# Two-layer trunk with long convolution, grouped attention, routed experts and normalization

A Trainium2 kernel in raw Bass, and a series of changes to it. Each change is traced through the code, then its result is given.

The kernel runs a `Fori(0, DEPTH)` loop on PE, ACT, DVE, the pool queue and the sync queue, and orders them by hand-written semaphores. The sync queue streams weight blocks into a ring of six slots, while the pool queue loads the smaller parameters and tables and clears `qm`. PE writes matmul results and transposes into eight PSUM banks, which ACT and DVE read out for the filter, attention, normalization and routing stages. The expert part handles sixteen experts as eight pairs: each pair runs one block of 64 positions per expert counted on the `main` semaphores, and up to three overflow blocks counted on `ovf`. An overflow block that is not needed is replaced by `skip`, which adds the same counts, so that every run advances each `ovf` semaphore by a fixed amount.

## The inputs

The reference program's inputs, by name, type and shape:

~~~text
x: float32 [1, 256, 1024]
c: float32 [1, 1024]
norm1_g: float32 [2, 1024]
norm2_g: float32 [2, 1024]
w_ada: float32 [2, 1024, 6144]
b_ada: float32 [2, 6144]
w_in: float32 [2, 1024, 6656]
w_sc: float32 [2, 3, 2304]
b_sc: float32 [2, 2304]
hf_w1: float32 [2, 33, 64]
hf_b1: float32 [2, 64]
hf_w2: float32 [2, 64, 64]
hf_b2: float32 [2, 64]
hf_w3: float32 [2, 64, 64]
hf_b3: float32 [2, 64]
hf_w4: float32 [2, 64, 1536]
hf_freq: float32 [2, 64]
hy_bias: float32 [2, 768]
w_br_h: float32 [2, 768, 1024]
w_br_a: float32 [2, 256, 1024]
w_out: float32 [2, 1024, 1024]
router_w: float32 [1024, 16]
router_bias: float32 [16]
moe_w1: float32 [2, 16, 1024, 512]
moe_w3: float32 [2, 16, 1024, 512]
moe_w2: float32 [2, 16, 512, 1024]
final_g: float32 [1024]
~~~

## The kernel

This version passes the check below. Parts that the changes do not touch are left out, as marked.

~~~python
from contextlib import ExitStack
import numpy as np
import concourse.bass as bass
from concourse import mybir
F32 = mybir.dt.float32
I32 = mybir.dt.int32
ALU = mybir.AluOpType
ACT = mybir.ActivationFunctionType
AX = mybir.AxisListType
P = 128
D = 1024
SEQ = 256
DEPTH = 2
NT = SEQ // P
ND = D // P
HY = 768
NH_CH = HY // P
NSC = 3 * NH_CH
EMB = 33
FFN = 64
HD = 64
HALF = HD // 2
GROUPS = 3
HPG = 4
HEADS = GROUPS * HPG
GW = HPG * HD
RADIUS = 64
DILATION = (1, 4, 16)
NE = 16
NG = 4
EPG = NE // NG
FE = 512
NF = FE // P
EPS = 1e-6
NEG = -1e30
CAP = 64
EXTRA = SEQ // CAP - 1
PAIRS = NE // 2
W = 512
HW2 = HY // 2
SCALE = HD ** -0.5
N_ADA = 6 * D // W
IN_A = 9
N_HEAD = N_ADA + IN_A + 7 + 2
BPP = 6
N_BLOCKS = N_HEAD + BPP * PAIRS
RING = 6
PER_SLOT = N_BLOCKS // RING
assert N_BLOCKS % RING == 0 and N_HEAD % RING == 0
C_ID = 0
C_CT = C_ID + P
C_ST = C_CT + NT * SEQ
C_IC = C_ST + NT * SEQ
C_IS = C_IC + NT * SEQ
C_COS = C_IS + NT * SEQ
C_SIN = C_COS + SEQ
C_MASK = C_SIN + 2 * SEQ
C_TRI = C_MASK + (NT + 2) * SEQ
C_ONE = C_TRI + P
C_IOTA = C_ONE + P
C_DESC = C_IOTA + CAP
C_ALL = C_DESC + NE
R_N1 = 0
R_N2 = R_N1 + ND
R_WSC = R_N2 + ND
R_BSC = R_WSC + 3 * NSC
R_HYB = R_BSC + NSC
R_ALL = R_HYB + NH_CH
INV2PI = float(np.float32(1.0 / (2.0 * np.pi)))
MAGIC = 1.5 * 2.0 ** 23
N_START = 6
N_SMALL = 16
N_CHAIN = 130
TWOPI_HI = 6.28125
TWOPI_LO = float(2.0 * np.pi - 6.28125)
PI_SAFE = 3.1415925
def constants():
# ... lines 78 to 96 left out
    tab[:, C_COS:C_COS + SEQ] = np.tile(np.cos(ang), (P // HALF, 1))
    tab[:, C_SIN:C_SIN + SEQ] = -np.tile(np.sin(ang), (P // HALF, 1))
    tab[:, C_SIN + SEQ:C_SIN + 2 * SEQ] = np.tile(np.sin(ang), (P // HALF, 1))
# ... lines 100 to 121 left out
def trunk_kernel(nc, t, out):
    with ExitStack() as ctx:
        def sb(name, shape, dt=F32):
            return ctx.enter_context(nc.sbuf_tensor(name, shape, dt))
        def sem(name):
            return ctx.enter_context(nc.semaphore(name))
# ... lines 128 to 136 left out
        KX = sb("KX", [P, HY])
# ... lines 138 to 161 left out
        AREA = 6656
        area = sb("area", [P, AREA])
        cut = [0]
        def region(size):
            a = area[:, cut[0]:cut[0] + size]
            cut[0] += size
            assert cut[0] <= AREA, cut[0]
            return a
# ... lines 170 to 213 left out
        bank = [ctx.enter_context(nc.psum_tensor(f"bank{i}", [P, 512], F32)) for i in range(8)]
# ... lines 215 to 225 left out
        def mask(g, qt):
            c = C_MASK + (qt if g == 0 else NT + g - 1) * SEQ
            return cst[:, c:c + SEQ]
# ... lines 229 to 288 left out
        p_br = sem("p_br")
        v_br = sem("v_br")
        p_mt = sem("p_mt")
        a_mt = sem("a_mt")
        p_wo = sem("p_wo")
        v_wo = sem("v_wo")
        p_lg = sem("p_lg")
        a_lg = sem("a_lg")
        v_oh = sem("v_oh")
        p_pos = sem("p_pos")
        v_rt = sem("v_rt")
        v_layer = sem("v_layer")
        v_fin = sem("v_fin")
        def block_sems(tag):
            return {n: sem(f"{n}_{tag}") for n in (
                "v_sel", "p_selT", "p_hg", "a_selT", "a_hg", "v_hg", "p_up", "a_sil", "v_act", "p_actT", "a_actT",
                "p_down", "a_yS", "v_yS", "p_sc", "v_acc")}
        def skip(eng, signals, at, times):
            for name, k in signals.items():
                at.wait_before(eng, name)
                eng.sem_inc(at.s[name], times * k)
        main = block_sems("m")
        ovf = block_sems("x")
        PE_SIGNALS = {"p_selT": 1, "p_hg": 2, "p_up": 1, "p_actT": 1, "p_down": 2, "p_sc": 4}
        ACT_SIGNALS = {"a_selT": 1, "a_hg": 1, "a_sil": 1, "a_actT": 1, "a_yS": 1}
        DVE_SIGNALS = {"v_sel": 1, "v_hg": 1, "v_act": 1, "v_yS": 1, "v_acc": 4}
        SIGNALS = {**PE_SIGNALS, **ACT_SIGNALS, **DVE_SIGNALS}
        class At:
            def __init__(self, sems, n):
                self.s, self.n = sems, n
            def wait(self, eng, name, k=None):
                k = SIGNALS[name] if k is None else k
                eng.wait_ge(self.s[name], self.n * SIGNALS[name] + k)
            def wait_before(self, eng, name):
                eng.wait_ge(self.s[name], self.n * SIGNALS[name])
        s_settled = sem("s_settled")
        def settle(eng):
            eng.sem_inc(s_settled, 1)
        block = ctx.enter_context(nc.Block())
        @block.sync
        def _(sp):
            sp.sem_inc(slots_free, RING)
            with sp.Fori(0, DEPTH) as L:
                def load(n, dst, src):
                    sp.wait_ge(slots_free, L * N_BLOCKS + (n + 1))
                    sp.dma_start(dst, src).then_inc(slot_in[n % RING], 16)
                n = 0
                for b in range(N_ADA):
                    load(n, ring[n % RING][:, :].rearrange("p (k f) -> p k f", f=W),
                         t["w_ada"][L, :, b * W:(b + 1) * W].rearrange("(k p) f -> p k f", p=P))
                    n += 1
                order = [("in", b) for b in range(IN_A)] + [("in", 9), ("brh", 0), ("in", 10), ("brh", 1),
                                                          ("in", 11), ("in", 12), ("bra", 0), ("out", 0), ("out", 1)]
                for kind, b in order:
                    if kind == "bra":
                        load(n, ring[n % RING][:, 0:2 * D].rearrange("p (k f) -> p k f", f=D),
                             t["w_br_a"][L, :, :].rearrange("(k p) f -> p k f", p=P))
                    elif kind == "brh":
                        load(n, ring[n % RING][:, 0:NH_CH * W].rearrange("p (k f) -> p k f", f=W),
                             t["w_br_h"][L, :, b * W:(b + 1) * W].rearrange("(k p) f -> p k f", p=P))
                    else:
                        src = t["w_in"] if kind == "in" else t["w_out"]
                        load(n, ring[n % RING][:, :].rearrange("p (k f) -> p k f", f=W),
                             src[L, :, b * W:(b + 1) * W].rearrange("(k p) f -> p k f", p=P))
                    n += 1
                assert n == N_HEAD
                with sp.Fori(0, PAIRS) as pr:
                    for j in range(BPP):
                        name = ("moe_w1", "moe_w3", "moe_w2")[j // 2]
                        f = FE if j < 4 else D
                        sp.wait_ge(slots_free, L * N_BLOCKS + pr * BPP + (N_HEAD + j + 1))
                        sp.dma_start(ring[j][:, :].rearrange("p (k f) -> p k f", f=f),
                                     t[name][L, pr * 2 + j % 2, :, :].rearrange("(k p) f -> p k f", p=P))\
                          .then_inc(slot_in[j], 16)
        @block.gpsimd
        def _(pool):
            with pool.Fori(0, DEPTH) as L:
                pool.wait_ge(v_layer, L)
                loads = [
                    (vrow[R_N1:R_N1 + ND, :], t["norm1_g"][L, :].rearrange("(k p) -> k p", p=P)),
                    (vrow[R_N2:R_N2 + ND, :], t["norm2_g"][L, :].rearrange("(k p) -> k p", p=P)),
                    (vrow[R_WSC:R_BSC, :], t["w_sc"][L, :, :].rearrange("j (k p) -> (j k) p", p=P)),
                    (vrow[R_BSC:R_HYB, :], t["b_sc"][L, :].rearrange("(k p) -> k p", p=P)),
                    (vrow[R_HYB:R_ALL, :], t["hy_bias"][L, :].rearrange("(k p) -> k p", p=P)),
                    (brow[:, :], t["b_ada"][L, :].rearrange("(k p) -> k p", p=P)),
                    (hrow[0:1, :], t["hf_b1"][L, :].rearrange("(a n) -> a n", a=1)),
                    (hrow[1:2, :], t["hf_b2"][L, :].rearrange("(a n) -> a n", a=1)),
                    (hrow[2:3, :], t["hf_b3"][L, :].rearrange("(a n) -> a n", a=1)),
                    (hrow[3:4, :], t["hf_freq"][L, :].rearrange("(a n) -> a n", a=1)),
                    (hw1[:, :], t["hf_w1"][L, :, :]),
                    (hw2[:, :], t["hf_w2"][L, :, :]),
                    (hw3[:, :], t["hf_w3"][L, :, :]),
                    (hw4, t["hf_w4"][L, :, :]),
                    (zpos[0:EMB, :], t["zpos"]),
                    (decay, t["decay"]),
                ]
                assert len(loads) == N_SMALL
                for dst, src in loads:
                    pool.dma_start(dst, src).then_inc(s_small, 16)
                for n, g in ((2, g1b), (5, g2b)):
                    pool.dma_start(g[:, :], t["b_ada"][L, n * D:(n + 1) * D].rearrange("(a n) -> a n", a=1)
                                   .to_broadcast([P, D])).then_inc(s_gbias, 16)
                pool.wait_ge(a_ks, (L + 1) * 8)
                pool.wait_ge(v_kx, (L + 1) * 2)
                pool.wait_ge(p_tr, L * 8 + 4)
                settle(pool)
                pool.memset(qm, 0.0).then_inc(g_qm, 1)
            pool.wait_ge(s_out, 16 * NT)
        @block.tensor
        def _(pe):
            def mm(dst, lhsT, rhs, start, stop):
                return pe.matmul(dst, lhsT, rhs, start=start, stop=stop, skip_group_check=True)
            pe.wait_ge(s_start, 16 * N_START)
            pe.transpose(bank[0][:, 0:ND], crow, ident[0:ND, 0:ND]).then_inc(p_c, 1)
            pe.wait_ge(v_c, 2)
            def free_after(done, value, n=1):
                pe.wait_ge(done, value)
                pe.sem_inc(slots_free, n)
            with pe.Fori(0, DEPTH) as L:
                def landed(n):
                    pe.wait_ge(slot_in[n % RING], (L * PER_SLOT + (n // RING + 1)) * 16)
                    return ring[n % RING]
                pe.wait_ge(s_small, (L + 1) * (16 * N_SMALL))
                pe.wait_ge(v_layer, L)
                pe.transpose(bank[6][:, 0:R_ALL], vrow[0:R_ALL, :], ident[0:R_ALL, 0:R_ALL])
                pe.transpose(bank[6][:, P:P + 6 * ND], brow[:, :], ident[0:6 * ND, 0:6 * ND])
                pe.transpose(bank[6][0:FFN, 2 * P:2 * P + 4], hrow[:, :], ident[0:4, 0:4]).then_inc(p_vec, 1)
                pe.wait_ge(v_vec, (L + 1) * 3)
                settle(pe)
                mm(bank[7][0:FFN, 0:SEQ], hw1[:, :], zpos[0:EMB, :], True, True).then_inc(p_fil, 1)
                for s, w in ((1, hw2), (2, hw3)):
                    pe.wait_ge(a_fh, L * 3 + s)
                    settle(pe)
                    mm(bank[7][0:FFN, 0:SEQ], w[:, :], fh[0:FFN, :], True, True).then_inc(p_fil, 1)
                pe.wait_ge(a_fh, (L + 1) * 3)
                u = 0
                for b in range(2):
                    for lt in range(NT):
                        for n in range(2):
                            if u >= 4:
                                pe.wait_ge(v_kt, L * 10 + u - 3)
                            mm(bank[u % 4][:, 0:HW2], fh[0:FFN, lt * P:(lt + 1) * P],
                               hw4[:, b * HY + n * HW2:b * HY + (n + 1) * HW2], True, True).then_inc(p_kt, 1)
                            u += 1
                pe.wait_ge(v_kt, (L + 1) * 10)
                u = 0
                for b, tab in ((0, ctab), (1, stab)):
                    for m in range(2):
                        for n in range(2):
                            if u >= 4:
                                pe.wait_ge(a_ks, L * 8 + u - 3)
                            for lt in range(NT):
                                last = mm(bank[u % 4][:, 0:HW2], tab[:, lt, m * P:(m + 1) * P],
                                          decay[:, b, lt, n * HW2:(n + 1) * HW2], lt == 0, lt == NT - 1)
# ... lines 443 to 475 left out
                def transposes_to_h(q):
                    pe.wait_ge(v_xn, L * 2 + q + 1)
                    for k in range(ND):
                        for tt in range(NT):
                            last = pe.transpose(bank[k // 2][:, (k % 2) * SEQ + tt * P:(k % 2) * SEQ + (tt + 1) * P],
                                                xn[:, tt, k * P:(k + 1) * P], ident)
                        if k % 2:
                            last.then_inc(p_tr, 1)
# ... lines 484 to 537 left out
                def attend(h):
                    pe.wait_ge(a_p, L * HEADS + h + 1)
                    if h >= 2:
                        pe.wait_ge(a_pt, L * HEADS + h - 1)
                    for qt in range(NT):
                        for kt in range(NT):
                            last = pe.transpose(bank[2 + h % 2][:, kt * SEQ + qt * P:kt * SEQ + (qt + 1) * P],
                                                sm[:, qt, kt * P:(kt + 1) * P], ident)
                    last.then_inc(p_pt, 1)
                def values(h):
                    pe.wait_ge(a_pt, L * HEADS + h + 1)
                    for qt in range(NT):
                        for kt in range(NT):
                            last = mm(bank[4 + 2 * qt + h // 8][:, (h % 8) * HD:(h % 8 + 1) * HD],
                                      pT[:, kt, qt * P:(qt + 1) * P], vv[:, kt, h * HD:(h + 1) * HD],
                                      kt == 0, kt == NT - 1)
                    last.then_inc(p_o, 1)
# ... lines 555 to 611 left out
                def branch(q, w, src, ks, o):
                    if q >= 1:
                        pe.wait_ge(v_br, L * 8 + 2 * q)
                    for tt in range(NT):
                        for k in range(ks):
                            last = mm(bank[2 + tt][:, :], src[:, k, tt * P:(tt + 1) * P], w[:, k, o:o + W],
                                      k == 0, k == ks - 1)
                        last.then_inc(p_br, 1)
# ... lines 620 to 641 left out
                    for tt in range(NT):
                        for k in range(ND):
                            last = mm(bank[2 * n + tt][:, :], mT[:, k, tt * P:(tt + 1) * P], w[:, k, :],
                                      k == 0, k == ND - 1)
                        last.then_inc(p_wo, 1)
                    free_after(p_wo, L * 4 + 2 * n + 2)
                pe.wait_ge(v_wo, (L + 1) * 4)
                transposes_to_h(1)
                pe.wait_ge(v_hT, (L + 1) * 8)
                for tt in range(NT):
                    for k in range(ND):
                        last = mm(bank[4][:, tt * NE:(tt + 1) * NE], hT[:, k, tt * P:(tt + 1) * P], router[:, k, :],
                                  k == 0, k == ND - 1)
                last.then_inc(p_lg, 1)
                pe.wait_ge(v_oh, L + 1)
                mm(bank[5][:, 0:NE], tri, rb[oh][:, 0, :], True, True)
                mm(bank[5][:, NE:2 * NE], ones, rb[oh][:, 0, :], True, False)
                mm(bank[5][:, NE:2 * NE], tri, rb[oh][:, 1, :], False, True)
                mm(bank[5][:, 2 * NE:3 * NE], ones, rb[oh][:, 0, :], True, False)
                mm(bank[5][:, 2 * NE:3 * NE], ones, rb[oh][:, 1, :], False, True).then_inc(p_pos, 1)
                pe.wait_ge(v_rt, L + 1)
                settle(pe)
                def expert_block(at, free):
                    at.wait(pe, "v_sel")
                    at.wait_before(pe, "v_acc")
                    for tt in range(NT):
                        last = pe.transpose(bank[4][:, tt * P:(tt + 1) * P], selg[:, tt, :], ident)
                    last.then_inc(at.s["p_selT"], 1)
                    for k in range(ND):
                        for tt in range(NT):
                            last = mm(bank[2 + k // 4][:, (k % 4) * P:(k % 4 + 1) * P], xn[:, tt, k * P:(k + 1) * P],
                                      sel[:, tt, :], tt == 0, tt == NT - 1)
                        if k % 4 == 3:
                            last.then_inc(at.s["p_hg"], 1)
                    at.wait(pe, "a_hg")
                    at.wait(pe, "v_hg")
                    for which in range(2):
                        for k in range(ND):
                            for e in range(2):
                                w = ring[2 * which + e][:, :].rearrange("p (k f) -> p k f", f=FE)
                                last = mm(bank[which][CAP * e:CAP * (e + 1), :], hg[:, k, CAP * e:CAP * (e + 1)],
                                          w[:, k, :], k == 0, k == ND - 1)
                        if which == 1:
                            last.then_inc(at.s["p_up"], 1)
                    if free:
                        at.wait(pe, "p_up")
                        pe.sem_inc(slots_free, 4)
                    at.wait(pe, "v_act")
                    for f in range(NF):
                        last = pe.transpose(bank[5][:, f * P:(f + 1) * P], act[:, f * P:(f + 1) * P], ident)
                    last.then_inc(at.s["p_actT"], 1)
                    at.wait(pe, "a_actT")
                    for n in range(2):
                        for f in range(NF):
                            for e in range(2):
                                w = ring[4 + e][:, :].rearrange("p (k f) -> p k f", f=D)
                                last = mm(bank[6 + n][CAP * e:CAP * (e + 1), :], actT[:, f, CAP * e:CAP * (e + 1)],
                                          w[:, f, n * W:(n + 1) * W], f == 0, f == NF - 1)
                        last.then_inc(at.s["p_down"], 1)
                    if free:
                        at.wait(pe, "p_down")
                        pe.sem_inc(slots_free, 2)
                    at.wait(pe, "a_yS")
                    at.wait(pe, "v_yS")
                    at.wait(pe, "a_selT")
                    for tt in range(NT):
                        for n in range(2):
                            mm(bank[2 + 2 * tt + n][:, :], selT[:, tt * P:(tt + 1) * P], yS[:, n * W:(n + 1) * W],
                               True, True).then_inc(at.s["p_sc"], 1)
                with pe.Fori(0, PAIRS) as pr:
                    n = pe.value_load(cnt_i[0:1, bass.ds(pr, 1)], min_val=0, max_val=SEQ)
                    for j in range(BPP):
                        pe.wait_ge(slot_in[j], (L * PER_SLOT + pr + (N_HEAD // RING + 1)) * 16)
                    run = L * PAIRS + pr
                    At(ovf, run * EXTRA).wait_before(pe, "v_acc")
                    with pe.If(n <= CAP):
                        expert_block(At(main, run), True)
                        skip(pe, PE_SIGNALS, At(ovf, run * EXTRA), EXTRA)
                    with pe.Else():
                        expert_block(At(main, run), False)
                        with pe.Fori(0, EXTRA) as b:
                            with pe.If(n > b * CAP + CAP):
                                At(main, run).wait(pe, "v_acc")
                                expert_block(At(ovf, run * EXTRA + b), False)
                            with pe.Else():
                                skip(pe, PE_SIGNALS, At(ovf, run * EXTRA + b), 1)
                        At(ovf, run * EXTRA + (EXTRA - 1)).wait(pe, "p_sc")
                        pe.sem_inc(slots_free, BPP)
        @block.scalar
        def _(sc):
            starts = [
                (cst[:, :], t["cst"]),
                (crow, t["c"][0, :].rearrange("(k p) -> k p", p=P)),
                (router[:, :, :], t["router_w"].rearrange("(k p) e -> p k e", p=P)),
                (rbias[:, :], t["router_bias"].rearrange("(a n) -> a n", a=1).to_broadcast([P, NE])),
                (x[:, 0, :], t["x"][0, 0:P, :]),
                (x[:, 1, :], t["x"][0, P:2 * P, :]),
            ]
            assert len(starts) == N_START
            for dst, src in starts:
                sc.dma_start(dst, src).then_inc(s_start, 16)
            sc.wait_ge(p_c, 1)
            sc.activation(stat[:, 0, 0:ND], bank[0][:, 0:ND], ACT.Sigmoid).then_inc(a_c, 1)
            sc.wait_ge(s_start, 16 * N_START)
            with sc.Fori(0, DEPTH) as L:
                for s in range(3):
                    sc.wait_ge(v_fu, L * 3 + s + 1)
                    sc.activation(fh[0:FFN, :], fu[0:FFN, :], ACT.Sin).then_inc(a_fh, 1)
                u = 0
                for dst in (Kr, Ks):
                    for m in range(2):
                        for n in range(2):
                            sc.wait_ge(p_ks, L * 9 + u + 1)
                            sc.activation(dst[:, m, n * HW2:(n + 1) * HW2], bank[u % 4][:, 0:HW2], ACT.Copy)\
                              .then_inc(a_ks, 1)
                            u += 1
                def squares(q):
                    for tt in range(NT):
                        last = sc.activation(xn[:, tt, :], x[:, tt, :], ACT.Square, scale=D ** -0.5,
                                             accum_out=ss[:, tt:tt + 1])
                    last.then_inc(a_chain, 1)
                    sc.wait_ge(a_chain, L * 2 + q + 1)
                    sc.activation(rs[:, :], ss[:, :], ACT.Sqrt, bias=eps[:, :]).then_inc(a_sq, 1)
                sc.wait_ge(p_kt, (L + 1) * 8)
                sc.wait_ge(v_layer, L)
                squares(0)
                for c in range(NSC):
                    sc.wait_ge(p_u, L * NSC + c + 1)
                    if c >= 2 * NH_CH + 1:
                        sc.wait_ge(v_u, L * NSC + c)
                    dst = x0T[:, c, :] if c < NH_CH else zvT[:, c - NH_CH, :] if c < 2 * NH_CH else tmp[:, 0:SEQ]
                    sc.activation(dst, bank[c % 4][:, 0:SEQ], ACT.Identity,
                                  bias=vT[:, R_BSC + c:R_BSC + c + 1],
                                  scale=vT[:, R_WSC + NSC + c:R_WSC + NSC + c + 1]).then_inc(a_u, 1)
                for tt in range(NT):
                    for half in range(2):
                        sc.wait_ge(p_v, L * 4 + 2 * tt + half + 1)
                        o, n = (0, GW) if half == 0 else (GW, W)
                        sc.activation(vv[:, tt, o:o + n], bank[6 + half][:, 0:n], ACT.Copy).then_inc(a_v, 1)
                for h in range(HEADS):
                    sc.wait_ge(v_s, L * HEADS + h + 1)
                    for qt in range(NT):
                        last = sc.activation(sm[:, qt, :], sm[:, qt, :], ACT.Exp,
                                             bias=stat[:, 2, h * NT + qt:h * NT + qt + 1], scale=SCALE,
                                             accum_out=stat[:, 1, h * NT + qt:h * NT + qt + 1])
                    last.then_inc(a_p, 1)
# ... lines 788 to 815 left out
                def expert_block(at):
                    at.wait(sc, "p_selT")
                    sc.activation(selT, bank[4][:, 0:SEQ], ACT.Copy).then_inc(at.s["a_selT"], 1)
                    at.wait(sc, "p_hg", 1)
                    for k in range(4):
                        last = sc.activation(hg[:, k, :], bank[2][:, k * P:(k + 1) * P], ACT.Identity,
                                             bias=modT[:, 3 * ND + k:3 * ND + k + 1], scale=A2[:, k:k + 1])
                    last.then_inc(at.s["a_hg"], 1)
                    at.wait(sc, "p_up")
                    sc.activation(sil, bank[0][:, :], ACT.Silu).then_inc(at.s["a_sil"], 1)
                    at.wait(sc, "p_actT")
                    sc.activation(actT[:, :, :].rearrange("p f s -> p (f s)"), bank[5][:, :], ACT.Copy)\
                      .then_inc(at.s["a_actT"], 1)
                    at.wait(sc, "p_down", 1)
                    sc.activation(yS[:, 0:W], bank[6][:, :], ACT.Copy).then_inc(at.s["a_yS"], 1)
                sc.wait_ge(v_rt, L + 1)
                with sc.Fori(0, PAIRS) as pr:
                    n = sc.value_load(cnt_i[0:1, bass.ds(pr, 1)], min_val=0, max_val=SEQ)
                    run = L * PAIRS + pr
                    At(ovf, run * EXTRA).wait_before(sc, "p_sc")
                    expert_block(At(main, run))
                    with sc.If(n <= CAP):
                        skip(sc, ACT_SIGNALS, At(ovf, run * EXTRA), EXTRA)
                    with sc.Else():
                        with sc.Fori(0, EXTRA) as b:
                            with sc.If(n > b * CAP + CAP):
                                At(main, run).wait(sc, "p_sc")
                                At(ovf, run * EXTRA + b).wait_before(sc, "p_sc")
                                expert_block(At(ovf, run * EXTRA + b))
                            with sc.Else():
                                skip(sc, ACT_SIGNALS, At(ovf, run * EXTRA + b), 1)
            sc.wait_ge(v_layer, DEPTH)
            sc.dma_start(fing, t["final_g"].rearrange("(a n) -> a n", a=1).to_broadcast([P, D])).then_inc(s_fing, 16)
            sc.wait_ge(v_layer, DEPTH)
            for tt in range(NT):
                last = sc.activation(xn[:, tt, :], x[:, tt, :], ACT.Square, scale=D ** -0.5,
                                     accum_out=ss[:, tt:tt + 1])
            last.then_inc(a_chain, 1)
            sc.wait_ge(a_chain, 2 * DEPTH + 1)
            sc.activation(rs[:, :], ss[:, :], ACT.Sqrt, bias=eps[:, :]).then_inc(a_sq, 1)
            for tt in range(NT):
                sc.wait_ge(v_fin, tt + 1)
                sc.dma_start(out[0, tt * P:(tt + 1) * P, :], xn[:, tt, :]).then_inc(s_out, 16)
            sc.wait_ge(s_out, 16 * NT)
        @block.vector
        def _(dv):
            dv.memset(eps[:, :], EPS)
            dv.memset(cpad[:, :, :], 0.0).then_inc(v_c, 1)
            dv.wait_ge(a_c, 1)
            dv.wait_ge(v_c, 1)
            dv.tensor_tensor(cpad[:, :, 0:1].rearrange("p k a -> p (k a)"), bank[0][:, 0:ND], stat[:, 0, 0:ND], ALU.mult)\
              .then_inc(v_c, 1)
            dv.wait_ge(s_start, 16 * N_START)
            count = [0]
            def rsqrt(link):
                link(dv.reciprocal(rs[:, :], rs[:, :]))
                link(dv.tensor_scalar(ss[:, :], ss[:, :], EPS, -0.5, ALU.add, ALU.mult))
                link(dv.tensor_tensor(ss[:, :], ss[:, :], rs[:, :], ALU.mult))
                link(dv.tensor_tensor(ss[:, :], ss[:, :], rs[:, :], ALU.mult))
                link(dv.scalar_tensor_tensor(rs[:, :], ss[:, :], 1.5, rs[:, :], ALU.add, ALU.mult))
            with dv.Fori(0, DEPTH) as L:
                def link(ins):
                    count[0] += 1
                    ins.then_inc(v_chain, 1)
                    dv.wait_ge(v_chain, L * N_CHAIN + count[0])
                dv.wait_ge(p_vec, L + 1)
                dv.tensor_copy(vT[:, :], bank[6][:, 0:R_ALL]).then_inc(v_vec, 1)
                dv.tensor_copy(bT[:, :], bank[6][:, P:P + 6 * ND]).then_inc(v_vec, 1)
# ... lines 884 to 917 left out
                    def post(n):
                        if n // 2 in (2, 5):
                            q = (n // 2 == 5) * 2 + n % 2
                            g = g1b if n // 2 == 2 else g2b
                            dv.wait_ge(p_mod, L * N_ADA + n + 1)
                            dv.tensor_tensor(g[:, (n % 2) * W:(n % 2 + 1) * W], bank[5][:, :],
                                             g[:, (n % 2) * W:(n % 2 + 1) * W], ALU.add).then_inc(v_mod, 1)
# ... lines 925 to 937 left out
                def norm(q, nsq):
                    dv.wait_ge(a_sq, nsq)
                    rsqrt(link)
                    for tt in range(NT):
                        last = dv.tensor_scalar(xn[:, tt, :], x[:, tt, :], rs[:, tt:tt + 1], None, ALU.mult)
                    return last
                def to_h(q, A, shift):
                    for j in range(4):
                        dv.wait_ge(p_tr, L * 8 + 4 * q + j + 1)
                        for k in (2 * j, 2 * j + 1):
                            last = dv.tensor_scalar(hT[:, k, :], bank[j][:, (k % 2) * SEQ:(k % 2 + 1) * SEQ],
                                                    A[:, k:k + 1], modT[:, shift + k:shift + k + 1], ALU.mult, ALU.add)
                        last.then_inc(v_hT, 1)
# ... lines 951 to 972 left out
                    for xx in range(2):
                        dv.tensor_tensor(dst[:, xx, :], src[:, xx * SEQ:(xx + 1) * SEQ], rcos, ALU.mult)
                    for xx in range(2):
                        last = dv.tensor_tensor(tv[:, xx, :], src[:, (1 - xx) * SEQ:(2 - xx) * SEQ],
                                                rsin[:, xx * SEQ:(xx + 1) * SEQ], ALU.mult)
                    link(last)
                    dv.tensor_tensor(dst, dst, tv, ALU.add).then_inc(v_qk, 1)
                    dv.wait_ge(v_qk, L * 6 + g + 1)
                dv.wait_ge(g_qm, L + 1)
                for h in range(HEADS):
                    g = h // HPG
                    if h % HPG == 0:
                        if h:
                            dv.wait_ge(p_s, L * HEADS + h)
                        for hh in range(HPG):
                            rows = slice(hh * HALF, (hh + 1) * HALF)
                            last = dv.tensor_copy(qm[rows, :, hh, :], qr[rows, g, :, :])
                        last.then_inc(v_qm, 1)
                    dv.wait_ge(p_s, L * HEADS + h + 1)
                    if h:
                        dv.wait_ge(p_pt, L * HEADS + h)
                    settle(dv)
                    for qt in range(NT):
                        last = dv.tensor_tensor_reduce(out=sm[:, qt, :], in0=bank[h % 2][:, qt * SEQ:(qt + 1) * SEQ],
                                                       in1=mask(g, qt), scale=1.0, scalar=-3e38, op0=ALU.add, op1=ALU.max,
                                                       accum_out=stat[:, 0, h * NT + qt:h * NT + qt + 1])
                    link(last)
                    dv.tensor_scalar(stat[:, 2, h * NT:(h + 1) * NT], stat[:, 0, h * NT:(h + 1) * NT], -SCALE, None,
                                     ALU.mult).then_inc(v_s, 1)
                n8 = HPG * NT
                m_ = stat[:, 0, 0:GROUPS * n8].rearrange("p (g a) -> p g a", g=GROUPS)
                d_ = stat[:, 3, 0:GROUPS * n8].rearrange("p (g a) -> p g a", g=GROUPS)
                e_ = stat[:, 4, 0:GROUPS * n8].rearrange("p (g a) -> p g a", g=GROUPS)
                s_ = stat[:, 1, 0:GROUPS * n8].rearrange("p (g a) -> p g a", g=GROUPS)
                w_ = stat[:, 5, 0:GROUPS * n8].rearrange("p (g a) -> p g a", g=GROUPS)
                M_ = stat[:, 6, 0:n8]
                dv.wait_ge(v_s, (L + 1) * HEADS)
                link(dv.tensor_tensor(M_, m_[:, 0, :], m_[:, 1, :], ALU.max))
                link(dv.tensor_tensor(M_, M_, m_[:, 2, :], ALU.max))
                for g in range(GROUPS):
                    last = dv.tensor_tensor(d_[:, g, :], m_[:, g, :], M_, ALU.subtract)
                last.then_inc(v_md, 1)
                dv.wait_ge(a_me, L + 1)
# ... lines 1016 to 1117 left out
                    last = dv.tensor_scalar(g4[pair][:, :, :, e], gmv, 1.0, -NEG, ALU.subtract, ALU.mult)
                link(last)
                link(dv.tensor_tensor(rt[tA], rt[tA], rt[pair], ALU.add))
                first_max(rb[oh1], rb[tA], NE, mx, rb[tD])
                link(dv.scalar_tensor_tensor(rt[tA], rt[oh1], 3.0 * NEG, rt[tA], ALU.mult, ALU.add))
                first_max(rb[oh2], rb[tA], NE, mx, rb[tD])
                dv.tensor_tensor(rt[oh], rt[oh1], rt[oh2], ALU.add).then_inc(v_oh, 1)
                dv.wait_ge(v_oh, L + 1)
                link(dv.tensor_tensor(rt[gate_], rt[oh], rt[score], ALU.mult))
                link(dv.tensor_reduce(mx, rb[gate_], AX.X, ALU.add))
                link(dv.reciprocal(mx, mx))
                for tt in range(NT):
                    last = dv.tensor_scalar(rb[gate_][:, tt, :], rb[gate_][:, tt, :], mx[:, tt:tt + 1], None, ALU.mult)
                link(last)
                dv.wait_ge(p_pos, L + 1)
                link(dv.scalar_tensor_tensor(rt[pos_], bank[5][:, 0:NT * NE], 1.0, rt[oh], ALU.add, ALU.mult))
                link(dv.tensor_scalar(rt[pos_], rt[pos_], 1.0, None, ALU.subtract))
                link(dv.tensor_copy(rt[tE][:, 0:NE], bank[5][:, 2 * NE:3 * NE]))
                dv.tensor_reduce(cnt_i[:, :], rt[tE][:, 0:NE].rearrange("p (a e) -> p a e", e=2), AX.X, ALU.max)\
                  .then_inc(v_rt, 1)
                dv.wait_ge(v_rt, L + 1)
                settle(dv)
                def expert_block(at, sems_link, base, first):
                    k = [0]
                    def blink(ins):
                        k[0] += 1
                        ins.then_inc(sems_link, 1)
                        dv.wait_ge(sems_link, base + k[0])
                    if not first:
                        blink(dv.tensor_scalar(posc, posc, float(CAP), None, ALU.subtract))
                    for tt in range(NT):
                        for j in range(2):
                            cols = slice(j * CAP, (j + 1) * CAP)
                            dv.tensor_scalar(sel[:, tt, cols], iota, posc[:, tt, j:j + 1], None, ALU.is_equal)
                            last = dv.tensor_scalar(selg[:, tt, cols], iota, posc[:, tt, j:j + 1],
                                                    gatec[:, tt, j:j + 1], ALU.is_equal, ALU.mult)
                    last.then_inc(at.s["v_sel"], 1)
                    at.wait(dv, "p_hg")
                    for kk in range(4, ND):
                        last = dv.tensor_scalar(hg[:, kk, :], bank[3][:, (kk - 4) * P:(kk - 3) * P], A2[:, kk:kk + 1],
                                                modT[:, 3 * ND + kk:3 * ND + kk + 1], ALU.mult, ALU.add)
                    last.then_inc(at.s["v_hg"], 1)
                    at.wait(dv, "a_sil")
                    dv.tensor_tensor(act, bank[1][:, :], sil, ALU.mult).then_inc(at.s["v_act"], 1)
                    at.wait(dv, "p_down")
                    dv.tensor_copy(yS[:, W:2 * W], bank[7][:, :]).then_inc(at.s["v_yS"], 1)
                    for tt in range(NT):
                        for n in range(2):
                            cols = slice(n * W, (n + 1) * W)
                            at.wait(dv, "p_sc", 2 * tt + n + 1)
                            dv.tensor_tensor(yacc[:, tt, cols], yacc[:, tt, cols], bank[2 + 2 * tt + n][:, :], ALU.add)\
                              .then_inc(at.s["v_acc"], 1)
                    at.wait(dv, "v_acc")
                    settle(dv)
                    assert k[0] == (0 if first else 1)
                with dv.Fori(0, PAIRS) as pr:
                    n = dv.value_load(cnt_i[0:1, bass.ds(pr, 1)], min_val=0, max_val=SEQ)
                    run = L * PAIRS + pr
                    for tt in range(NT):
                        dv.tensor_copy(posc[:, tt, :], rb[pos_][:, tt, bass.ds(pr * 2, 2)])
                        last = dv.tensor_copy(gatec[:, tt, :], rb[gate_][:, tt, bass.ds(pr * 2, 2)])
                    last.then_inc(v_moe, 1)
                    dv.wait_ge(v_moe, run + 1)
                    expert_block(At(main, run), None, None, True)
                    with dv.If(n <= CAP):
                        skip(dv, DVE_SIGNALS, At(ovf, run * EXTRA), EXTRA)
                        dv.sem_inc(v_ovf, EXTRA)
                    with dv.Else():
                        with dv.Fori(0, EXTRA) as b:
                            with dv.If(n > b * CAP + CAP):
                                ob = run * EXTRA + b
                                expert_block(At(ovf, ob), v_ovf, ob, False)
                            with dv.Else():
                                skip(dv, DVE_SIGNALS, At(ovf, run * EXTRA + b), 1)
                                dv.sem_inc(v_ovf, 1)
                for tt in range(NT):
                    link(dv.tensor_tensor(yacc[:, tt, :], yacc[:, tt, :], g2b[:, :], ALU.mult))
                    last = dv.tensor_tensor(x[:, tt, :], x[:, tt, :], yacc[:, tt, :], ALU.add)
                last.then_inc(v_layer, 1)
                assert count[0] == N_CHAIN, count[0]
            L = DEPTH
            dv.wait_ge(a_sq, 2 * DEPTH + 1)
            def link_end(ins):
                count[0] += 1
                ins.then_inc(v_chain, 1)
                dv.wait_ge(v_chain, (DEPTH - 1) * N_CHAIN + count[0])
            rsqrt(link_end)
            dv.wait_ge(s_fing, 16)
            for tt in range(NT):
                dv.scalar_tensor_tensor(xn[:, tt, :], x[:, tt, :], rs[:, tt:tt + 1], fing, ALU.mult, ALU.mult)\
                  .then_inc(v_fin, 1)
_INS = ["x", "c", "norm1_g", "norm2_g", "w_ada", "b_ada", "w_in", "w_sc", "b_sc", "hf_w1", "hf_b1", "hf_w2", "hf_b2",
        "hf_w3", "hf_b3", "hf_w4", "hf_freq", "hy_bias", "w_br_h", "w_br_a", "w_out", "router_w", "router_bias",
        "moe_w1", "moe_w3", "moe_w2", "final_g"]
def kernel(**inputs):
# ... lines 1213 to 1216 left out
    for name in _INS:
        a = np.ascontiguousarray(inputs[name])
        arrays[f"in_{name}_dram"] = a
        t[name] = nc.dram_tensor(f"in_{name}_dram", a.shape, mybir.dt.from_np(a.dtype), kind="ExternalInput").ap()
    for name, a in zip(("cst", "decay", "zpos"), constants()):
        arrays[f"in_{name}_dram"] = a
        t[name] = nc.dram_tensor(f"in_{name}_dram", a.shape, F32, kind="ExternalInput").ap()
    out = nc.dram_tensor("out_0_dram", (1, SEQ, D), F32, kind="ExternalOutput").ap()
# ... lines 1225 to 1228 left out
~~~

## The check

Each version is built for the chip and then run in the instruction-level simulator with its race detector on. The run must end, and the outputs must be finite and agree with the reference within bounds. A version can fail by a data race (a PSUM bank conflict among them), a semaphore race, a deadlock, NaN or inf, wrong values, a read of memory that it has not written, or a refusal by the build. The simulator fills memory that was never written with NaN and refuses most reads of bytes that still belong to an earlier tile.

## Change 1, to the kernel above

~~~diff
--- before.py
+++ after.py
@@ -716,7 +716,8 @@
                     At(ovf, run * EXTRA).wait_before(pe, "v_acc")
                     with pe.If(n <= CAP):
                         expert_block(At(main, run), True)
-                        skip(pe, PE_SIGNALS, At(ovf, run * EXTRA), EXTRA)
+                        for name, k in PE_SIGNALS.items():
+                            pe.sem_inc(ovf[name], EXTRA * k)
                     with pe.Else():
                         expert_block(At(main, run), False)
                         with pe.Fori(0, EXTRA) as b:
@@ -835,7 +836,8 @@
                     At(ovf, run * EXTRA).wait_before(sc, "p_sc")
                     expert_block(At(main, run))
                     with sc.If(n <= CAP):
-                        skip(sc, ACT_SIGNALS, At(ovf, run * EXTRA), EXTRA)
+                        for name, k in ACT_SIGNALS.items():
+                            sc.sem_inc(ovf[name], EXTRA * k)
                     with sc.Else():
                         with sc.Fori(0, EXTRA) as b:
                             with sc.If(n > b * CAP + CAP):
~~~

In the `n <= CAP` branch on the PE and ACT engines, the change replaces `skip` with a loop of bare `sem_inc` calls on the `ovf` semaphores. Two things are to be checked: whether the PE wait on `ovf["v_acc"]` implies that every earlier increment of the `PE_SIGNALS` semaphores has landed, and whether the ACT wait on `ovf["p_sc"]` implies the same for the `ACT_SIGNALS` semaphores.

On PE each run begins with `At(ovf, run * EXTRA).wait_before(pe, "v_acc")`, a wait for `run * 12`. Every earlier run adds exactly 12 to `v_acc`, so the wait needs them all. In an overflow block DVE adds its fourth `v_acc` behind waits for all of `p_hg`, `p_down` and `p_sc`. `p_selT`, `p_up` and `p_actT` are awaited by ACT before `a_selT`, `a_sil` and `a_actT`, which PE or DVE awaits before that point. All six counts of such a block have landed. Counts from skipped passes are PE's own semaphore ops, which the Trainium skill's page "PSUM — Partial Sum Buffer" places on the sequencer itself, earlier in the same stream.

On ACT the wait is `At(ovf, run * EXTRA).wait_before(sc, "p_sc")`, again `run * 12`; a short run gives 3 × 4 and a long one three passes of 4. PE issues the four `p_sc` matmuls of a block behind waits on `a_hg`, `a_actT`, `a_yS` and `a_selT`, and on `v_act`, which DVE raises after `a_sil`. The fourth `p_sc` therefore covers all five ACT counts, and adding 3 to each meets no older wait early.

Verdict: it passes the check.

Result: the version passed the check.

## Change 2, to the kernel above

~~~diff
--- before.py
+++ after.py
@@ -1180,7 +1180,8 @@
                     dv.wait_ge(v_moe, run + 1)
                     expert_block(At(main, run), None, None, True)
                     with dv.If(n <= CAP):
-                        skip(dv, DVE_SIGNALS, At(ovf, run * EXTRA), EXTRA)
+                        for name, k in DVE_SIGNALS.items():
+                            dv.sem_inc(ovf[name], EXTRA * k)
                         dv.sem_inc(v_ovf, EXTRA)
                     with dv.Else():
                         with dv.Fori(0, EXTRA) as b:
@@ -1188,7 +1189,8 @@
                                 ob = run * EXTRA + b
                                 expert_block(At(ovf, ob), v_ovf, ob, False)
                             with dv.Else():
-                                skip(dv, DVE_SIGNALS, At(ovf, run * EXTRA + b), 1)
+                                for name, k in DVE_SIGNALS.items():
+                                    dv.sem_inc(ovf[name], k)
                                 dv.sem_inc(v_ovf, 1)
                 for tt in range(NT):
                     link(dv.tensor_tensor(yacc[:, tt, :], yacc[:, tt, :], g2b[:, :], ALU.mult))
~~~

On the vector engine, the change replaces both `skip` calls with bare `sem_inc` loops over the `DVE_SIGNALS` semaphores in `ovf`. Two things are to be checked: whether all increments from earlier runs have landed on those semaphores when the `n <= CAP` branch adds its own, and whether all increments from an overflow `expert_block` have landed when a later pass of `b` takes the inner `Else`.

An overflow `expert_block` on DVE closes with `at.wait(dv, "v_acc")`, which needs all four `v_acc` increments of that block. The other four are covered earlier. PE awaits `v_sel` before the matmuls that raise `p_hg`, which DVE awaits. PE awaits `v_hg` before `p_up`, ACT then raises `a_sil`, and DVE awaits it. PE awaits `v_act` before `p_actT` and the later `p_down`, and `v_yS` before `p_sc`; DVE awaits both. When the `n <= CAP` branch of a later run adds 3 to four semaphores and 12 to `v_acc`, no engine increment from an earlier run is outstanding. Adds made in earlier branches came from the same DVE sequencer.

In the inner loop the test is `n > b * CAP + CAP`, with thresholds 64, 128 and 192, so the passes that run come first. A pass in the inner `Else` follows a block that has already passed its own `v_acc` wait. It adds 1, 1, 1, 1 and 4, which keeps each run at three passes, and PE's wait for `run * 12` on `v_acc` still counts correctly.

Verdict: it passes the check.

Result: the version passed the check.

## Change 3, to the kernel above

This one passes the check and is taken as given; a later change starts from it.

~~~diff
--- before.py
+++ after.py
@@ -307,6 +307,10 @@
             for name, k in signals.items():
                 at.wait_before(eng, name)
                 eng.sem_inc(at.s[name], times * k)
+        def first_credit(eng, signals):
+            for sems in (main, ovf):
+                for name in signals:
+                    eng.sem_inc(sems[name], 1)
         main = block_sems("m")
         ovf = block_sems("x")
         PE_SIGNALS = {"p_selT": 1, "p_hg": 2, "p_up": 1, "p_actT": 1, "p_down": 2, "p_sc": 4}
~~~

## Change 4, on top of change 3

~~~diff
--- before.py
+++ after.py
@@ -322,9 +322,9 @@
                 self.s, self.n = sems, n
             def wait(self, eng, name, k=None):
                 k = SIGNALS[name] if k is None else k
-                eng.wait_ge(self.s[name], self.n * SIGNALS[name] + k)
+                eng.wait_ge(self.s[name], self.n * SIGNALS[name] + (k + 1))
             def wait_before(self, eng, name):
-                eng.wait_ge(self.s[name], self.n * SIGNALS[name])
+                eng.wait_ge(self.s[name], self.n * SIGNALS[name] + 1)
         s_settled = sem("s_settled")
         def settle(eng):
             eng.sem_inc(s_settled, 1)
@@ -367,7 +367,7 @@
         @block.gpsimd
         def _(pool):
             with pool.Fori(0, DEPTH) as L:
-                pool.wait_ge(v_layer, L)
+                pool.wait_ge(v_layer, L + 1)
                 loads = [
                     (vrow[R_N1:R_N1 + ND, :], t["norm1_g"][L, :].rearrange("(k p) -> k p", p=P)),
                     (vrow[R_N2:R_N2 + ND, :], t["norm2_g"][L, :].rearrange("(k p) -> k p", p=P)),
@@ -402,6 +402,7 @@
         def _(pe):
             def mm(dst, lhsT, rhs, start, stop):
                 return pe.matmul(dst, lhsT, rhs, start=start, stop=stop, skip_group_check=True)
+            first_credit(pe, PE_SIGNALS)
             pe.wait_ge(s_start, 16 * N_START)
             pe.transpose(bank[0][:, 0:ND], crow, ident[0:ND, 0:ND]).then_inc(p_c, 1)
             pe.wait_ge(v_c, 2)
@@ -413,7 +414,7 @@
                     pe.wait_ge(slot_in[n % RING], (L * PER_SLOT + (n // RING + 1)) * 16)
                     return ring[n % RING]
                 pe.wait_ge(s_small, (L + 1) * (16 * N_SMALL))
-                pe.wait_ge(v_layer, L)
+                pe.wait_ge(v_layer, L + 1)
                 pe.transpose(bank[6][:, 0:R_ALL], vrow[0:R_ALL, :], ident[0:R_ALL, 0:R_ALL])
                 pe.transpose(bank[6][:, P:P + 6 * ND], brow[:, :], ident[0:6 * ND, 0:6 * ND])
                 pe.transpose(bank[6][0:FFN, 2 * P:2 * P + 4], hrow[:, :], ident[0:4, 0:4]).then_inc(p_vec, 1)
@@ -744,6 +745,7 @@
             assert len(starts) == N_START
             for dst, src in starts:
                 sc.dma_start(dst, src).then_inc(s_start, 16)
+            first_credit(sc, ACT_SIGNALS)
             sc.wait_ge(p_c, 1)
             sc.activation(stat[:, 0, 0:ND], bank[0][:, 0:ND], ACT.Sigmoid).then_inc(a_c, 1)
             sc.wait_ge(s_start, 16 * N_START)
@@ -767,7 +769,7 @@
                     sc.wait_ge(a_chain, L * 2 + q + 1)
                     sc.activation(rs[:, :], ss[:, :], ACT.Sqrt, bias=eps[:, :]).then_inc(a_sq, 1)
                 sc.wait_ge(p_kt, (L + 1) * 8)
-                sc.wait_ge(v_layer, L)
+                sc.wait_ge(v_layer, L + 1)
                 squares(0)
                 for c in range(NSC):
                     sc.wait_ge(p_u, L * NSC + c + 1)
@@ -848,9 +850,9 @@
                                 expert_block(At(ovf, run * EXTRA + b))
                             with sc.Else():
                                 skip(sc, ACT_SIGNALS, At(ovf, run * EXTRA + b), 1)
-            sc.wait_ge(v_layer, DEPTH)
+            sc.wait_ge(v_layer, DEPTH + 1)
             sc.dma_start(fing, t["final_g"].rearrange("(a n) -> a n", a=1).to_broadcast([P, D])).then_inc(s_fing, 16)
-            sc.wait_ge(v_layer, DEPTH)
+            sc.wait_ge(v_layer, DEPTH + 1)
             for tt in range(NT):
                 last = sc.activation(xn[:, tt, :], x[:, tt, :], ACT.Square, scale=D ** -0.5,
                                      accum_out=ss[:, tt:tt + 1])
@@ -863,6 +865,8 @@
             sc.wait_ge(s_out, 16 * NT)
         @block.vector
         def _(dv):
+            first_credit(dv, DVE_SIGNALS)
+            dv.sem_inc(v_layer, 1)
             dv.memset(eps[:, :], EPS)
             dv.memset(cpad[:, :, :], 0.0).then_inc(v_c, 1)
             dv.wait_ge(a_c, 1)
~~~

The change gives every `main` and `ovf` semaphore and `v_layer` a starting credit of one and raises their wait thresholds by one. Two things are to be checked: whether each `main` and `ovf` semaphore gets exactly one credit, matched in every wait and ordered with later increments, and whether every wait on `v_layer` counts the credit that `dv.sem_inc(v_layer, 1)` adds.

`block_sems` makes 16 names. `PE_SIGNALS` has 6, `ACT_SIGNALS` 5 and `DVE_SIGNALS` 5, with no name in two of them. Each of the three engines calls `first_credit` once, outside its layer loop, and the helper goes over `main` and `ovf`. Each of the 32 semaphores thus gets 1, from the engine that raises it later. The waits in `skip` and in the three `expert_block` functions go through `At.wait` and `At.wait_before`, and both methods now add 1, also for a partial `k` such as `at.wait(sc, "p_hg", 1)`. The credits precede `pe.wait_ge(s_start, 16 * N_START)`, `sc.wait_ge(p_c, 1)` and `dv.wait_ge(a_c, 1)`, so none hangs on another engine. A wait for `n * SIGNALS[name] + (k + 1)` passes when the credit and the same increments have come.

`dv.sem_inc(v_layer, 1)` precedes DVE's first wait, and `last.then_inc(v_layer, 1)` adds 1 per layer. The pool, PE and ACT waits in the loop become `L + 1`: 1 at `L = 0`, the credit alone, and 2 at `L = 1`, which needs layer 0. ACT's two closing waits become `DEPTH + 1`, 3, which needs both layers.

Verdict: it passes the check.

Result: the version passed the check.

## Change 5, on top of change 1

~~~diff
--- before.py
+++ after.py
@@ -660,7 +660,6 @@
                 mm(bank[5][:, 2 * NE:3 * NE], ones, rb[oh][:, 0, :], True, False)
                 mm(bank[5][:, 2 * NE:3 * NE], ones, rb[oh][:, 1, :], False, True).then_inc(p_pos, 1)
                 pe.wait_ge(v_rt, L + 1)
-                settle(pe)
                 def expert_block(at, free):
                     at.wait(pe, "v_sel")
                     at.wait_before(pe, "v_acc")
@@ -836,8 +835,7 @@
                     At(ovf, run * EXTRA).wait_before(sc, "p_sc")
                     expert_block(At(main, run))
                     with sc.If(n <= CAP):
-                        for name, k in ACT_SIGNALS.items():
-                            sc.sem_inc(ovf[name], EXTRA * k)
+                        skip(sc, ACT_SIGNALS, At(ovf, run * EXTRA), EXTRA)
                     with sc.Else():
                         with sc.Fori(0, EXTRA) as b:
                             with sc.If(n > b * CAP + CAP):
~~~

The change removes `settle(pe)` after the PE wait on `v_rt` and puts `skip` back in the ACT engine's `n <= CAP` branch. Two things are to be checked: whether the wait on `v_rt` alone orders `pe.value_load` after the write of `cnt_i`, and whether every `ovf` count that `skip` awaits on ACT is reached by increments already issued.

DVE writes `cnt_i` once a layer, in the `dv.tensor_reduce` that carries `.then_inc(v_rt, 1)`. PE waits with `pe.wait_ge(v_rt, L + 1)`, so the first layer needs one count and the second needs two, each from the reduction of that layer. `pe.value_load(cnt_i[0:1, bass.ds(pr, 1)], ...)` comes later in PE's stream, inside `pe.Fori(0, PAIRS)`. The removed `settle(pe)` was `eng.sem_inc(s_settled, 1)`: it has no wait and released none of PE's reads. The load is ordered by `v_rt`.

On ACT, `skip` waits for `run * EXTRA` on each of five `ovf` semaphores, since all `ACT_SIGNALS` are 1. An earlier short run added `EXTRA`, 3, and an earlier long run three passes of 1, from a block or from the inner `skip`; run 0 awaits 0. All of these stand earlier in ACT's stream. ACT has also passed `At(ovf, run * EXTRA).wait_before(sc, "p_sc")`, and PE raises an overflow block's `p_sc` only after awaiting `a_hg`, `a_actT`, `a_yS` and `a_selT`, and `v_act`, which follows `a_sil`. The counts are present when `skip` looks, so it cannot block.

Verdict: it passes the check.

Result: the version passed the check.
